# A change to a kernel

A Trainium2 kernel in Tile. Each change is traced through the code before it is run; then its result is given, and at the end why.

## The inputs

From the reference program:

~~~python
D_MODEL = 1024
BATCH = 1
SEQ = 512
DEPTH = 2
DEC_BATCH = 8
DEC_SEQ = 8
PAST_LEN = 4096
PAGE_SIZE = 128
N_AB = (DEPTH + 1) // 2
N_C = DEPTH // 2
RMS_EPS = 1e-6
LN_EPS = 1e-5
RET_HEADS = 4
RET_DK = 128
RET_DV = 128
RET_WIDTH = RET_HEADS * RET_DV
RET_CHUNK = 128
ROPE_BASE = 10000.0
GM_GROUPS = 4
GM_GROUP_DIM = 128
GM_WIDTH = GM_GROUPS * GM_GROUP_DIM
GM_CHUNK = 128
AB_SPLITS = [RET_HEADS * RET_DK, 2 * RET_HEADS * RET_DK, 2 * RET_HEADS * RET_DK + RET_WIDTH,
             2 * RET_HEADS * RET_DK + 2 * RET_WIDTH, 2 * RET_HEADS * RET_DK + 2 * RET_WIDTH + GM_WIDTH]
AB_IN = 2 * RET_HEADS * RET_DK + 2 * RET_WIDTH + 2 * GM_WIDTH
AB_OUT = RET_WIDTH + GM_WIDTH
SWA_HEADS = 16
SWA_KV_HEADS = 2
SWA_HD = 64
SWA_GROUP = SWA_HEADS // SWA_KV_HEADS
WINDOW = 128
SWA_SPLITS = [SWA_HEADS * SWA_HD, (SWA_HEADS + SWA_KV_HEADS) * SWA_HD]
SWA_IN = (SWA_HEADS + 2 * SWA_KV_HEADS) * SWA_HD
SWA_OUT = SWA_HEADS * SWA_HD
D_FF = 4 * D_MODEL
def setup_inputs(seed: int = 0) -> dict:
    key = jax.random.key(seed)
    ks = jax.random.split(key, 24)
    f32 = jnp.float32
    nrm = lambda k, shape, scale: jax.random.normal(k, shape, f32) * scale
    return {
        "x_prompt": nrm(ks[0], (BATCH, SEQ, D_MODEL), 1.0),
        "x_sample": nrm(ks[1], (DEC_BATCH, DEC_SEQ, D_MODEL), 1.0),
        "state_ret": nrm(ks[2], (N_AB, DEC_BATCH, RET_HEADS, RET_DK, RET_DV), 1.0),
        "cache_swa_k": nrm(ks[3], (N_C, DEC_BATCH, WINDOW, SWA_KV_HEADS, SWA_HD), 1.0),
        "cache_swa_v": nrm(ks[4], (N_C, DEC_BATCH, WINDOW, SWA_KV_HEADS, SWA_HD), 1.0),
        "norm_mix": 1.0 + nrm(ks[5], (DEPTH, D_MODEL), 0.05),
        "norm_mlp": 1.0 + nrm(ks[6], (DEPTH, D_MODEL), 0.05),
        "norm_final": 1.0 + nrm(ks[7], (D_MODEL,), 0.05),
        "ab_w_in": nrm(ks[8], (N_AB, D_MODEL, AB_IN), D_MODEL ** -0.5),
        "ab_w_s": nrm(ks[9], (N_AB, GM_GROUPS, GM_CHUNK, GM_CHUNK), GM_CHUNK ** -0.5),
        "ab_b_s": 1.0 + nrm(ks[10], (N_AB, GM_GROUPS, GM_CHUNK), 0.1),
        "ab_ln_g": 1.0 + nrm(ks[11], (N_AB, GM_GROUPS, GM_GROUP_DIM), 0.05),
        "ab_ln_b": nrm(ks[12], (N_AB, GM_GROUPS, GM_GROUP_DIM), 0.05),
        "ab_w_o": nrm(ks[13], (N_AB, AB_OUT, D_MODEL), AB_OUT ** -0.5),
        "swa_w_qkv": nrm(ks[14], (N_C, D_MODEL, SWA_IN), D_MODEL ** -0.5),
        "swa_b_qkv": nrm(ks[15], (N_C, SWA_IN), 0.02),
        "swa_sinks": nrm(ks[16], (N_C, SWA_HEADS), 0.5),
        "swa_w_o": nrm(ks[17], (N_C, SWA_OUT, D_MODEL), SWA_OUT ** -0.5),
        "swa_b_o": nrm(ks[18], (N_C, D_MODEL), 0.02),
        "mlp_w_up": nrm(ks[19], (DEPTH, D_MODEL, D_FF), D_MODEL ** -0.5),
        "mlp_w_down": nrm(ks[20], (DEPTH, D_FF, D_MODEL), D_FF ** -0.5),
    }
def setup_inputs(seed=0):
    import zlib
    import numpy as np
    out = dict(_drawn_inputs(seed))
    spreads = {}
    factors = {'swa_sinks': 8.0, 'swa_b_o': 4.74}
    for name, (base, spread) in spreads.items():
        noise = np.random.default_rng([zlib.crc32(name.encode()), seed]).standard_normal(out[name].shape)
        drawn = base * np.exp(spread * noise) if base else spread * noise
        out[name] = __import__('jax').numpy.asarray(drawn.astype(out[name].dtype))
    for name, factor in factors.items():
        out[name] = (out[name] * factor).astype(out[name].dtype)
    return out
~~~

## The kernel

This version passes the check below. Parts that the changes do not touch are left out, as marked.

~~~python
from contextlib import ExitStack
import numpy as np
import concourse.bacc as bacc
import concourse.bass as bass
import concourse.tile as tile
from concourse import mybir
from concourse.bass_utils import run_bass_kernel_spmd
from concourse._compat import with_exitstack
F32 = mybir.dt.float32
F32R = mybir.dt.float32r
AF = mybir.ActivationFunctionType
ALU = mybir.AluOpType
AX = mybir.AxisListType
PSUM = bass.MemoryType.PSUM
P = 128
D = 1024
KC = D // P
NP = 512
NS = 64
T = NP + NS
TH = T // 2
NB = NP // P
DB = 8
DL = 8
NH = 4
W = 128
FB = 16
PAST = 4096
SCALE_R = 128 ** -0.5
SCALE_S = 64 ** -0.5
RMS_EPS = 1e-6
# ... lines 32 to 37 stand in the diff
def consts0():
    out, where = [], {}
    def put(name, a):
        a = np.asarray(a, np.float32)
        full = np.zeros((P, a.shape[1]), np.float32)
        full[: a.shape[0]] = a
        where[name] = (sum(x.shape[1] for x in out), a.shape[1])
        out.append(full)
    inv = (10000.0 ** (-np.arange(64, dtype=np.float64) / 64)).astype(np.float32)
    pos = np.concatenate([np.arange(NP), np.tile(PAST + np.arange(DL), DB)]).astype(np.float32)
    ang = inv[:, None] * pos[None, :]
    c, s = np.cos(ang), np.sin(ang)
    rot = np.stack([np.concatenate([c, c]), np.concatenate([s, -s])])
# ... lines 51 to 53 left out
    put("dec", np.concatenate(
        [np.where(diff >= 0, pow_g(h, np.maximum(diff, 0)), 0) * sc for h in range(NH)], axis=1))
    row = [np.concatenate([pow_g(h, i + 1), np.tile(pow_g(h, np.arange(DL) + 1.0), DB)]) * sc for h in range(NH)]
    put("qdec", np.broadcast_to(np.concatenate(row), (P, NH * (P + NS))))
    put("kdec", np.stack([pow_g(h, P - 1 - i) for h in range(NH)], axis=1))
    t = np.arange(NS)
    put("kdecs", np.stack([pow_g(h, DL - 1 - t % DL) for h in range(NH)], axis=1))
    ds = t[None, :] % DL - t[:, None] % DL
    same = (t[None, :] // DL == t[:, None] // DL) & (ds >= 0)
# ... lines 63 to 66 left out
    return np.concatenate(out, axis=1), where, rot.astype(np.float32)
def consts1():
# ... lines 69 to 71 left out
    band = (rel >= 0) & (rel <= W)
    l = np.arange(P)[:, None] % DL
    w = np.arange(P)[None, :]
    cache = (W + l - w >= 0) & (W + l - w <= W)
    t = np.arange(NS)[None, :]
    parts, where, off = [], {}, 0
    new = np.concatenate([(t // DL == b) & (t % DL <= l) for b in range(DB)], axis=1)
    for name, a in (("band", band), ("cache", cache), ("new", new)):
        where[name] = (off, a.shape[1])
        off += a.shape[1]
        parts.append(np.where(a, 0.0, MINF).astype(np.float32))
    return np.concatenate(parts, axis=1), where
C0, C0W, ROT = consts0()
C1, C1W = consts1()
COL = {"mix0": 0, "mlp0": 8, "mix1": 16, "mlp1": 24, "fin": 32, "b_o": 40, "b_qkv": 48, "sink_s": 58}
NCOL = 59
@with_exitstack
def hybrid_step(ctx: ExitStack, tc: tile.TileContext, a, o):
    nc = tc.nc
    keep = ctx.enter_context(tc.tile_pool(name="keep", bufs=1))
    wp = ctx.enter_context(tc.tile_pool(name="wp", bufs=3))
    ps = ctx.enter_context(tc.tile_pool(name="ps", bufs=2, space=PSUM))
    def halves(ap):
        return ap.rearrange("p (a b) -> p a b", a=2)
    def acc_tile(name="acc"):
        t = ps.tile([P, 2, 512], F32, name=name, tag="acc", bufs=2)
# ... lines 98 to 110 stand in the diff
                            pattern=[[-1, P]], channel_multiplier=1)
    ones_d = keep.tile([P, P], F32, name="ones_d")
    nc.gpsimd.memset(ones_d, 1.0 / D)
# ... lines 114 to 120 stand in the diff
        lo = wp.tile([P, 1024], F32R, name="wlo", tag="wlo", bufs=3)
        nc.vector.tensor_tensor(out=lo, in0=raw, in1=hi.bitcast(F32), op=ALU.subtract)
        return hi, lo
    def gemm(srcs, xs):
        acc, view = acc_tile()
        n = len(xs)
        for pi, src in enumerate(srcs):
            hi, lo = piece(src)
            for kk in range(8):
                k = pi * 8 + kk
                xh, xl = xs[k]
                ws = slice(kk * P, (kk + 1) * P)
                for si, (w_, x_) in enumerate(((hi, xh), (hi, xl), (lo, xh))):
                    for hf in range(2):
                        nc.tensor.matmul(acc[:, hf, 0:TH], lhsT=w_[:, ws], rhs=x_[:, hf * TH:(hf + 1) * TH],
                                         start=(k == 0 and si == 0), stop=(k == n - 1 and si == 2))
        return view
# ... lines 138 to 152 stand in the diff
        return out
# ... lines 154 to 167 stand in the diff
                lo = keep.tile([P, T], F32R, name="xlo", tag="xlo", bufs=8)
                nc.scalar.activation(out=hi, in_=h[c], func=AF.Copy, scale=g)
                nc.vector.scalar_tensor_tensor(out=lo, in0=h[c], scalar=g, in1=hi.bitcast(F32),
# ... lines 171 to 183 stand in the diff
            nc.vector.tensor_tensor(out=hv, in0=view, in1=hv, op=ALU.add)
        else:
# ... lines 186 to 196 stand in the diff
                    hi = mp.tile([P, T], F32R, name="ahi", tag="ahi", bufs=FB)
                    lo = mp.tile([P, T], F32R, name="alo", tag="alo", bufs=FB)
                    sq = mp.tile([P, T], F32, name="asq", tag="asq")
                    nc.scalar.activation(out=hi, in_=t, func=AF.Square)
                    nc.scalar.activation(out=sq, in_=t, func=AF.Square)
                    nc.gpsimd.tensor_tensor(out=lo, in0=sq, in1=hi.bitcast(F32), op=ALU.subtract)
                    acts.append((hi, lo))
                for dc in range(KC):
                    view = gemm([w_down[fb, dc, 0], w_down[fb, dc, 1]], acts)
                    add_residual(dc, view)
                    if fb == 1:
# ... lines 208 to 225 stand in the diff
                                    in1=con("tris")[0:NS, None, :].broadcast_to([NS, NH, NS]), op=ALU.mult)
            ones_v = mp.tile([P, P], F32, name="ones_v", bufs=1)
# ... lines 228 to 239 stand in the diff
            def keep_out(k, src):
                hi = mp.tile([P, T], F32R, name="ohi", tag="w", bufs=NW)
                lo = mp.tile([P, T], F32R, name="olo", tag="w", bufs=NW)
                split(mp, src, hi, lo)
                outs[k] = (hi, lo)
            def rotary(view, out):
                t1 = mp.tile([P, T], F32, name="t1", tag="w", bufs=NW)
                t2 = mp.tile([P, T], F32, name="t2", tag="w", bufs=NW)
                nc.vector.tensor_tensor(out=halves(t1), in0=view, in1=halves(cosr), op=ALU.mult)
                nc.vector.tensor_tensor(out=halves(t2[0:64]), in0=view[64:128], in1=halves(sinr[64:128]), op=ALU.mult)
                nc.vector.tensor_tensor(out=halves(t2[64:128]), in0=view[0:64], in1=halves(sinr[0:64]), op=ALU.mult)
                nc.gpsimd.tensor_tensor(out=out, in0=t1, in1=t2, op=ALU.add)
            def to_tokens(src):
                tp, tq = m_tile("tp"), m_tile("tq")
                for n in range(NB):
                    nc.tensor.transpose(out=tp[:, n * P:(n + 1) * P], in_=src[:, n * P:(n + 1) * P], identity=ident)
                nc.tensor.transpose(out=tq[0:NS, 0:P], in_=src[:, NP:T], identity=ident)
                return tp, tq
            def retention(hd):
                gk = float(pow_g(hd, P))
# ... lines 260 to 266 stand in the diff
                kT = mp.tile([P, T], F32, name="kT", tag="w", bufs=NW)
                rotary(view, kT)
                tp, tq = to_tokens(vz)
                vt = mp.tile([P, NB, P], F32, name="vt", tag="w", bufs=NW)
                nc.scalar.copy(out=vt, in_=tp)
                vs = mp.tile([NS, P], F32, name="vs", tag="vs")
                nc.scalar.copy(out=vs, in_=tq[0:NS, 0:P])
                vm = mp.tile([NS, DB, P], F32, name="vm", bufs=1)
                nc.gpsimd.tensor_tensor(out=vm, in0=vs[:, None, :].broadcast_to([NS, DB, P]),
                                        in1=con("blk")[0:NS, :, None].broadcast_to([NS, DB, P]), op=ALU.mult)
                view = gemm([a["w_in"][hd]], xs)
                qT = mp.tile([P, T], F32, name="qT", tag="w", bufs=NW)
                rotary(view, qT)
                tp, tq = to_tokens(kT)
                kt = mp.tile([P, NB, P], F32, name="kt", tag="w", bufs=NW)
                nc.scalar.activation(out=kt, in_=tp, func=AF.Copy, scale=con("kdec")[:, hd:hd + 1])
                ks = mp.tile([NS, P], F32, name="ks", tag="ks")
                nc.scalar.activation(out=ks, in_=tq[0:NS, 0:P], func=AF.Copy, scale=con("kdecs")[0:NS, hd:hd + 1])
                qd = mp.tile([P, T], F32, name="qd", tag="w", bufs=NW)
                dec = con("qdec")[:, hd * (P + NS):(hd + 1) * (P + NS)]
                nc.gpsimd.tensor_tensor(out=qd[:, 0:NP].rearrange("p (n i) -> p n i", n=NB),
                                        in0=qT[:, 0:NP].rearrange("p (n i) -> p n i", n=NB),
                                        in1=dec[:, None, 0:P].broadcast_to([P, NB, P]), op=ALU.mult)
                nc.gpsimd.tensor_tensor(out=qd[:, NP:T], in0=qT[:, NP:T], in1=dec[:, P:P + NS], op=ALU.mult)
                view_g = gemm([a["w_in"][12 + hd]], xs)
                kv = m_tile("kv")
# ... lines 293 to 311 left out
                nc.vector.tensor_tensor(out=sds, in0=scs[0:NS, 0:NS], in1=con("decs")[0:NS, hd * NS:(hd + 1) * NS],
                                        op=ALU.mult)
                oT = mp.tile([P, T], F32, name="oT", tag="w", bufs=NW)
                op_ = m_tile("op")
                for n in range(NB):
                    s_ = slice(n * P, (n + 1) * P)
                    nc.tensor.matmul(op_[:, s_], lhsT=vt[:, n, :], rhs=sd[:, n, :], start=True, stop=(n == 0))
                    if n > 0:
                        nc.tensor.matmul(op_[:, s_], lhsT=st[:, n - 1, :], rhs=qd[:, s_], start=False, stop=True)
                nc.scalar.copy(out=oT[:, 0:NP], in_=op_)
                os_ = m_tile("os")
                nc.tensor.matmul(os_[:, 0:NS], lhsT=vs, rhs=sds, start=True, stop=False)
                for b in range(DB):
                    nc.tensor.matmul(os_[:, b * DL:(b + 1) * DL], lhsT=s0[:, b, :],
                                     rhs=qd[:, NP + b * DL:NP + (b + 1) * DL], start=False, stop=(b == DB - 1))
                nc.scalar.copy(out=oT[:, NP:T], in_=os_[:, 0:NS])
                for hf in range(2):
                    kvs = m_tile("kvs")
                    nc.tensor.matmul(kvs, lhsT=ks, rhs=vm[:, hf * 4:(hf + 1) * 4, :], start=True, stop=True)
                    nc.vector.scalar_tensor_tensor(out=s0[:, hf * 4:(hf + 1) * 4, :].rearrange("p b v -> p (b v)"),
                                                   in0=s0[:, hf * 4:(hf + 1) * 4, :].rearrange("p b v -> p (b v)"),
                                                   scalar=g8, in1=kvs, op0=ALU.mult, op1=ALU.add)
                nc.sync.dma_start(out=o["ret_s"][:, hd].rearrange("b d v -> d b v"), in_=s0)
                gz = mp.tile([P, T], F32, name="gz", tag="w", bufs=NW)
                nc.vector.tensor_tensor(out=halves(gz), in0=view_g, in1=rv, op=ALU.mult)
# ... lines 337 to 348 stand in the diff
            def gmlp(g):
                view = gemm([a["w_in"][20 + g]], xs)
                gz = mp.tile([P, T], F32, name="gvz", tag="w", bufs=NW)
                nc.vector.tensor_tensor(out=halves(gz), in0=view, in1=rv, op=ALU.mult)
                nc.scalar.activation(out=gz, in_=gz, func=AF.Gelu)
                view_u = gemm([a["w_in"][16 + g]], xs)
                tp, tq = to_tokens(gz)
                blocks = [(P, tp[:, n * P:(n + 1) * P]) for n in range(NB)] + [(NS, tq[0:NS, 0:P])]
                mv = mp.tile([P, NB + 1, 2], F32, name="mv", tag="mv")
                nc.gpsimd.memset(mv, 1.0)
                for n, (rows_, src) in enumerate(blocks):
                    bst = mp.tile([P, 6], F32, name="bst", tag="bst", bufs=4)
                    nc.vector.bn_stats(out=bst[0:rows_], in_=src)
                    nc.vector.bn_aggr(out=mv[0:rows_, n, :], in_=bst[0:rows_])
                var = mv[:, :, 1]
                rl = mp.tile([P, NB + 1], F32, name="rl", tag="rl")
                newton_rsqrt(mp, var, [P, NB + 1], eps_l, LN_EPS, "rl", rl)
                gvn = mp.tile([P, NB + 1, P], F32, name="gvn", tag="gvn")
                for n, (rows_, src) in enumerate(blocks):
                    nc.vector.tensor_scalar(out=gvn[0:rows_, n, :], in0=src, scalar1=mv[0:rows_, n, 0:1],
                                            scalar2=rl[0:rows_, n:n + 1], op0=ALU.subtract, op1=ALU.mult)
                gs = slice(g * P, (g + 1) * P)
                for rows_, ns_ in ((P, slice(0, NB)), (NS, slice(NB, NB + 1))):
                    k = ns_.stop - ns_.start
                    v_ = gvn[0:rows_, ns_, :]
                    nc.gpsimd.tensor_tensor(out=v_, in0=v_, in1=ln_g[0:rows_, None, gs].broadcast_to([rows_, k, P]),
                                            op=ALU.mult)
                    nc.gpsimd.tensor_tensor(out=v_, in0=v_, in1=ln_b[0:rows_, None, gs].broadcast_to([rows_, k, P]),
                                            op=ALU.add)
                nc.sync.dma_start(out=o["gm"][:, gs], in_=gvn[0:NS, NB, :])
                gu = mp.tile([P, T], F32, name="gu", tag="w", bufs=NW)
                nc.vector.tensor_tensor(out=halves(gu), in0=view_u, in1=rv, op=ALU.mult)
                nc.scalar.activation(out=gu, in_=gu, func=AF.Gelu)
                mx, mxs = m_tile("mx"), m_tile("mxs")
                for n in range(NB):
                    nc.tensor.matmul(mx[:, n * P:(n + 1) * P], lhsT=gvn[:, n, :], rhs=wst[:, g, :],
                                     start=True, stop=True)
                nc.tensor.matmul(mxs[:, 0:NS], lhsT=gvn[0:NS, NB, :], rhs=ws8[:, g, :], start=True, stop=True)
                om = mp.tile([P, T], F32, name="om", tag="w", bufs=NW)
                nc.vector.tensor_tensor(out=om[:, 0:NP].rearrange("p (n i) -> p n i", n=NB),
                                        in0=mx.rearrange("p (n i) -> p n i", n=NB),
                                        in1=b_s[:, None, gs].broadcast_to([P, NB, P]), op=ALU.add)
                nc.vector.tensor_tensor(out=om[:, NP:T].rearrange("p (b l) -> p b l", b=DB),
                                        in0=mxs[:, 0:NS].rearrange("p (b l) -> p b l", b=DB),
                                        in1=b_s[:, None, g * P:g * P + DL].broadcast_to([P, DB, DL]), op=ALU.add)
                nc.gpsimd.tensor_tensor(out=gu, in0=gu, in1=om, op=ALU.mult)
                keep_out(4 + g, gu)
            for i in range(NH):
                retention(i)
            for i in range(NH):
                gmlp(i)
            for dc in range(KC):
                view = gemm([a["w_o0"][dc]], outs)
                add_residual(dc, view)
                nxt.chunk(dc)
# ... lines 404 to 416 stand in the diff
                off, wd = C1W[name]
                return cst[:, off:off + wd]
# ... lines 419 to 438 stand in the diff
            for n in range(NB):
                nc.tensor.transpose(out=tp[:, n * P:(n + 1) * P], in_=vT[:, n * P:(n + 1) * P], identity=ident)
            nc.tensor.transpose(out=tq[0:NS, 0:P], in_=vT[:, NP:T], identity=ident)
            nc.tensor.transpose(out=tq[0:NS, P:2 * P], in_=kT[:, NP:T], identity=ident)
            nc.tensor.transpose(out=tq[:, 2 * P:3 * P], in_=kT[:, NP - P:NP], identity=ident)
            vt = mp.tile([P, NB, P], F32, name="vt1", bufs=1)
            nc.scalar.copy(out=vt, in_=tp)
            kvs = mp.tile([NS, 2, P], F32, name="kvs1", bufs=1)
            nc.vector.tensor_copy(out=kvs, in_=tq[0:NS, 0:2 * P])
            klast = mp.tile([P, P], F32, name="klast", bufs=1)
            nc.vector.tensor_copy(out=klast, in_=tq[:, 2 * P:3 * P])
            vs = kvs[:, 0, :]
# ... lines 451 to 498 stand in the diff
                for np_ in range(2):
                    tp = m_tile("tpp")
                    first = 1 if np_ == 0 else 0
                    for i in range(first, 4):
                        n, half = 2 * np_ + i // 2, i % 2
                        nc.tensor.transpose(out=tp[:, i * P:(i + 1) * P], in_=s[:, n, half * P:(half + 1) * P],
                                            identity=ident)
                    dst = pT[:, 2 * np_:2 * np_ + 2].rearrange("p n h i -> p (n h i)")
                    if np_ == 0:
                        nc.scalar.copy(out=dst[:, P:512], in_=tp[:, P:512])
                    else:
                        nc.vector.tensor_copy(out=dst, in_=tp)
                return pT
            def attend(c, q):
                ss = [attend_head(c, kv, q) for kv in range(2)]
                pts = [transpose_p(s) for s in ss]
                op_ = m_tile("op1")
                for n in range(NB):
                    for half in range(0 if n else 1, 2):
                        for kv in range(2):
                            nc.tensor.matmul(op_[kv * 64:(kv + 1) * 64, n * P:(n + 1) * P],
                                             lhsT=vt[:, n - 1 + half, kv * 64:(kv + 1) * 64],
                                             rhs=pts[kv][:, n, half, :],
                                             start=(half == 1 and n == 0) or (half == 0), stop=(half == 1),
                                             skip_group_check=True)
                hi, lo = outs[c]
                nc.scalar.copy(out=hi[:, 0:NP], in_=op_)
                nc.vector.tensor_tensor(out=lo[:, 0:NP], in0=op_, in1=hi.bitcast(F32)[:, 0:NP], op=ALU.subtract)
# ... lines 527 to 540 stand in the diff
                    spv = sp[:, 0:384].rearrange("p (b w) -> p b w", b=2)
                    nc.vector.tensor_tensor(out=s[:, :, 0:W], in0=spv[:, :, 0:W],
                                            in1=con("cache")[:, None, :].broadcast_to([P, 2, W]), op=ALU.add)
# ... lines 544 to 550 stand in the diff
                        nc.tensor.transpose(out=tp[0:NS, i * 256 + P:(i + 1) * 256], in_=s[:, i, P:192],
                                            identity=ident)
                    pT = mp.tile([P, 2, 2, P], F32, name="pTS", tag="pTS")
                    tv = tp.rearrange("p (b h i) -> p b h i", b=2, h=2)
                    nc.vector.tensor_copy(out=pT[:, :, 0, :], in_=tv[:, :, 0, :])
# ... lines 556 to 573 stand in the diff
                    nc.vector.tensor_tensor(out=lo[:, NP:T], in0=os_[:, c, :], in1=hi.bitcast(F32)[:, NP:T],
# ... lines 575 to 582 stand in the diff
            attend_samples()
            attend(*pending.pop())
            for dc in range(KC):
                view = gemm([a["w_o1"][dc]], outs)
                add_residual(dc, view, cols[:, COL["b_o"] + dc:COL["b_o"] + dc + 1])
# ... lines 588 to 612 stand in the diff
    "ret_s": (DB, NH, P, P),
    "gm": (NS, 512),
    "ck_p": (P, P),
    "cv_p": (P, P),
    "ck_s": (DB, W, P),
    "cv_s": (DB, W, P),
}
def layouts(i):
    def chunks(w):
        r, c = w.shape
        return w.reshape(r // P, P, c // P, P).transpose(2, 1, 0, 3)
    def down(w):
        return w.reshape(2, 2, 8, P, KC, P).transpose(0, 4, 1, 3, 2, 5)
    def cols(v):
        return v.reshape(-1, P).T
    x = np.concatenate([i["x_prompt"][0], i["x_sample"].reshape(NS, D)])
    wq = i["swa_w_qkv"][0]
    wq = np.concatenate([wq[:, :D].reshape(D, 2, 8, 64).transpose(0, 2, 1, 3).reshape(D, D), wq[:, D:]], axis=1)
# ... lines 631 to 634 left out
    sinks = i["swa_sinks"][0]
    out = {
# ... lines 637 to 645 left out
        "ws8": np.tile(ws[:, :DL, :DL].transpose(2, 0, 1), (DB, 1, DB)),
# ... lines 647 to 680 left out
~~~

## The check

Each version is built for the chip and then run in the instruction-level simulator with its race detector on. The run must end, and the outputs must be finite and agree with the reference within bounds. A version can fail by a data race, a semaphore race, a deadlock, NaN or inf, wrong values, a read of memory that it has not written, or a refusal by the build. The simulator fills memory that was never written with NaN and refuses most reads of bytes that still belong to an earlier tile. Tile gives a tile its slot at its first write; tiles of one tag take their slots in the order in which the code first writes them, while other ready work may be reordered; a deadlock over slots is found when the kernel is built.

## Change 1, to the kernel above

~~~diff
--- before.py
+++ after.py
@@ -32,6 +32,7 @@
 LN_EPS = 1e-5
 MINF = -1e30
 NW = 23
+NK = 8
 LOG_G = np.log1p(-np.exp2(-5.0 - np.arange(NH, dtype=np.float32))).astype(np.float32)
 def pow_g(h, e):
     return np.exp(LOG_G[h] * np.asarray(e, np.float32)).astype(np.float32)
@@ -98,13 +99,13 @@
         return t, t[:, :, 0:TH]
     def m_tile(name="m"):
         return ps.tile([P, 512], F32, name=name, tag="m", bufs=4)
+    cols = keep.tile([P, NCOL], F32, name="cols")
+    nc.scalar.dma_start(out=cols, in_=a["cols"])
     h = []
     for c in range(KC):
         t = keep.tile([P, T], F32, name=f"h{c}")
-        (nc.sync if c % 2 == 0 else nc.scalar).dma_start(out=t, in_=a["xT"][c])
+        nc.sync.dma_start(out=t, in_=a["xT"][c])
         h.append(t)
-    cols = keep.tile([P, NCOL], F32, name="cols")
-    nc.sync.dma_start(out=cols, in_=a["cols"])
     ident = keep.tile([P, P], F32, name="ident")
     nc.gpsimd.memset(ident, 0.0)
     nc.gpsimd.affine_select(out=ident, in_=ident, compare_op=ALU.not_equal, fill=1.0, base=0,
@@ -114,7 +115,7 @@
     eps_r = keep.tile([P, 1], F32, name="eps_r")
     nc.gpsimd.memset(eps_r, RMS_EPS)
     def piece(src):
-        raw = wp.tile([P, 1024], F32, name="raw", tag="raw", bufs=4)
+        raw = wp.tile([P, 1024], F32, name="raw", tag="raw", bufs=3)
         nc.sync.dma_start(out=raw, in_=src.rearrange("p k c -> p (k c)"))
         hi = wp.tile([P, 1024], F32R, name="whi", tag="whi", bufs=3)
         nc.scalar.copy(out=hi, in_=raw)
@@ -138,15 +139,20 @@
     def split(pool, src, hi, lo):
         nc.scalar.copy(out=hi, in_=src)
         nc.vector.tensor_tensor(out=lo, in0=src, in1=hi.bitcast(F32), op=ALU.subtract)
+    def mean_rsqrt(ones, sq, out):
+        ms = [m_tile("ms") for _ in range(2)]
+        for hf in range(2):
+            nc.tensor.matmul(ms[hf][:, 0:TH], lhsT=ones, rhs=sq[:, hf * TH:(hf + 1) * TH], start=True, stop=True)
+        x = keep.tile([P, T], F32, name="msx", tag="ks", bufs=NK)
+        for hf in range(2):
+            nc.scalar.copy(out=x[:, hf * TH:(hf + 1) * TH], in_=ms[hf][:, 0:TH])
+        newton_rsqrt(keep, x, [P, T], eps_r, RMS_EPS, "ks", out)
     def newton_rsqrt(pool, ms, shape, eps_col, eps, tag, out):
-        r0 = pool.tile(shape, F32, name="rs0", tag=tag + "a")
-        x = pool.tile(shape, F32, name="rsx", tag=tag + "b")
-        r0v, xv, outv = r0, x, out
-        if len(ms.shape) == 3 and len(shape) == 2:
-            r0v, xv, outv = halves(r0), halves(x), halves(out)
-        nc.scalar.activation(out=r0v, in_=ms, func=AF.Abs_reciprocal_sqrt, bias=eps_col)
-        nc.vector.tensor_scalar(out=xv, in0=ms, scalar1=eps, scalar2=None, op0=ALU.add)
-        nc.vector.tensor_tensor(out=x, in0=x, in1=r0, op=ALU.mult)
+        bufs = NK if pool is keep else 2
+        r0 = pool.tile(shape, F32, name="rs0", tag=tag, bufs=bufs)
+        x = pool.tile(shape, F32, name="rsx", tag=tag, bufs=bufs)
+        nc.scalar.activation(out=r0, in_=ms, func=AF.Abs_reciprocal_sqrt, bias=eps_col)
+        nc.vector.scalar_tensor_tensor(out=x, in0=ms, scalar=eps, in1=r0, op0=ALU.add, op1=ALU.mult)
         nc.vector.tensor_tensor(out=x, in0=x, in1=r0, op=ALU.mult)
         nc.vector.tensor_scalar(out=x, in0=x, scalar1=-0.5, scalar2=1.5, op0=ALU.mult, op1=ALU.add)
         nc.vector.tensor_tensor(out=out, in0=x, in1=r0, op=ALU.mult)
@@ -154,14 +160,18 @@
     class Norm:
         def __init__(self, gcol, prep=True):
             self.gcol, self.prep, self.xs = gcol, prep, []
-            self.ssq = keep.tile([P, T], F32, name="ssq", tag="ssq", bufs=2)
+            self.ssq = keep.tile([P, T], F32, name="ssq", tag="ks", bufs=NK)
         def chunk(self, c):
+            self.operands(c)
+            self.square(c)
+        def square(self, c):
             if c == 0:
                 nc.scalar.activation(out=self.ssq, in_=h[c], func=AF.Square)
             else:
-                sq = keep.tile([P, T], F32, name="sq", tag="sq", bufs=2)
+                sq = keep.tile([P, T], F32, name="sq", tag="ks", bufs=NK)
                 nc.scalar.activation(out=sq, in_=h[c], func=AF.Square)
                 nc.gpsimd.tensor_tensor(out=self.ssq, in0=self.ssq, in1=sq, op=ALU.add)
+        def operands(self, c):
             if self.prep:
                 g = cols[:, self.gcol + c:self.gcol + c + 1]
                 hi = keep.tile([P, T], F32R, name="xhi", tag="xhi", bufs=8)
@@ -171,13 +181,9 @@
                                                op0=ALU.mult, op1=ALU.subtract)
                 self.xs.append((hi, lo))
         def finish(self):
-            acc, view = acc_tile("ms")
-            for hf in range(2):
-                nc.tensor.matmul(acc[:, hf, 0:TH], lhsT=ones_d, rhs=self.ssq[:, hf * TH:(hf + 1) * TH],
-                                 start=True, stop=True)
-            self.rstd = keep.tile([P, T], F32, name="rstd", tag="rstd", bufs=2)
-            newton_rsqrt(keep, view, [P, T], eps_r, RMS_EPS, "rs", self.rstd)
-            return self
+            self.rstd = keep.tile([P, T], F32, name="rstd", tag="ks", bufs=NK)
+            mean_rsqrt(ones_d, self.ssq, self.rstd)
+            return halves(self.rstd)
     def add_residual(dc, view, bias=None):
         hv = halves(h[dc])
         if bias is None:
@@ -186,11 +192,12 @@
             nc.vector.scalar_tensor_tensor(out=hv, in0=view, scalar=bias, in1=hv, op0=ALU.add, op1=ALU.add)
     def mlp(norm, w_up, w_down, nxt):
         with tc.tile_pool(name="mlp", bufs=2) as mp:
-            rv = halves(norm.rstd)
+            rv = None
             for fb in range(2):
                 acts = []
                 for fc in range(FB):
                     view = gemm([w_up[fb * FB + fc]], norm.xs)
+                    rv = norm.finish() if rv is None else rv
                     t = mp.tile([P, T], F32, name="t", tag="t")
                     nc.vector.scalar_tensor_tensor(out=halves(t), in0=view, scalar=0.0, in1=rv,
                                                    op0=ALU.max, op1=ALU.mult)
@@ -208,18 +215,22 @@
                         nxt.chunk(dc)
     def mixer0(norm, nxt):
         with tc.tile_pool(name="mx0", bufs=2) as mp:
+            xs = norm.xs
+            view_v0 = gemm([a["w_in"][8]], xs)
+            for c in range(KC):
+                norm.square(c)
             cst = mp.tile([P, C0.shape[1]], F32, name="cst", bufs=1)
-            nc.scalar.dma_start(out=cst, in_=a["c0"])
+            nc.sync.dma_start(out=cst, in_=a["c0"])
             def con(name):
                 off, wd = C0W[name]
                 return cst[:, off:off + wd]
             rows = mp.tile([P, 3 * 512], F32, name="rows", bufs=1)
-            nc.scalar.dma_start(out=rows, in_=a["rows"].partition_broadcast(P))
+            nc.sync.dma_start(out=rows, in_=a["rows"].partition_broadcast(P))
             ln_g, ln_b, b_s = (rows[:, i * 512:(i + 1) * 512] for i in range(3))
             wst = mp.tile([P, NH, P], F32, name="wst", bufs=1)
-            nc.scalar.dma_start(out=wst, in_=a["wst"])
+            nc.sync.dma_start(out=wst, in_=a["wst"])
             ws8 = mp.tile([NS, NH, NS], F32, name="ws8", bufs=1)
-            nc.scalar.dma_start(out=ws8, in_=a["ws8"])
+            nc.sync.dma_start(out=ws8, in_=a["ws8"])
             nc.gpsimd.tensor_tensor(out=wst, in0=wst, in1=con("tri")[:, None, :].broadcast_to([P, NH, P]),
                                     op=ALU.mult)
             nc.gpsimd.tensor_tensor(out=ws8, in0=ws8,
@@ -228,12 +239,12 @@
             nc.gpsimd.memset(ones_v, 1.0 / P)
             eps_l = mp.tile([P, 1], F32, name="eps_l", bufs=1)
             nc.gpsimd.memset(eps_l, LN_EPS)
-            xs, rstd = norm.xs, norm.rstd
-            rv = halves(rstd)
+            rv = norm.finish()
+            rstd = norm.rstd
             cosr = mp.tile([P, T], F32, name="cosr", bufs=1)
             sinr = mp.tile([P, T], F32, name="sinr", bufs=1)
-            nc.scalar.dma_start(out=cosr, in_=a["rot"][0])
-            nc.scalar.dma_start(out=sinr, in_=a["rot"][1])
+            nc.sync.dma_start(out=cosr, in_=a["rot"][0])
+            nc.sync.dma_start(out=sinr, in_=a["rot"][1])
             nc.vector.tensor_tensor(out=cosr, in0=cosr, in1=rstd, op=ALU.mult)
             nc.vector.tensor_tensor(out=sinr, in0=sinr, in1=rstd, op=ALU.mult)
             outs = [None] * KC
@@ -260,7 +271,7 @@
                 g8 = float(pow_g(hd, DL))
                 s0 = mp.tile([P, DB, P], F32, name="s0", tag="s0")
                 nc.sync.dma_start(out=s0, in_=a["s0"][hd])
-                view = gemm([a["w_in"][8 + hd]], xs)
+                view = gemm([a["w_in"][8 + hd]], xs) if hd else view_v0
                 vz = mp.tile([P, T], F32, name="vz", tag="w", bufs=NW)
                 nc.vector.tensor_tensor(out=halves(vz), in0=view, in1=rv, op=ALU.mult)
                 view = gemm([a["w_in"][4 + hd]], xs)
@@ -337,12 +348,8 @@
                 nc.scalar.activation(out=gz, in_=gz, func=AF.Silu)
                 osq = mp.tile([P, T], F32, name="osq", tag="w", bufs=NW)
                 nc.scalar.activation(out=osq, in_=oT, func=AF.Square)
-                acc, mv = acc_tile("mso")
-                for hf in range(2):
-                    nc.tensor.matmul(acc[:, hf, 0:TH], lhsT=ones_v, rhs=osq[:, hf * TH:(hf + 1) * TH],
-                                     start=True, stop=True)
                 ro = mp.tile([P, T], F32, name="ro", tag="w", bufs=NW)
-                newton_rsqrt(keep, mv, [P, T], eps_r, RMS_EPS, "rs", ro)
+                mean_rsqrt(ones_v, osq, ro)
                 nc.gpsimd.tensor_tensor(out=gz, in0=gz, in1=oT, op=ALU.mult)
                 nc.vector.tensor_tensor(out=gz, in0=gz, in1=ro, op=ALU.mult)
                 keep_out(hd, gz)
@@ -404,13 +411,9 @@
     def mixer1(norm, nxt):
         with tc.tile_pool(name="mx1", bufs=2) as mp:
             cst = mp.tile([P, C1.shape[1]], F32, name="cst1", bufs=1)
-            nc.scalar.dma_start(out=cst, in_=a["c1"])
+            nc.sync.dma_start(out=cst, in_=a["c1"])
             sinks = mp.tile([P, 16], F32, name="sinks", bufs=1)
-            nc.scalar.dma_start(out=sinks, in_=a["sinks"].partition_broadcast(P))
-            ck = mp.tile([P, DB, W], F32, name="ck", bufs=1)
-            nc.scalar.dma_start(out=ck, in_=a["ckT"])
-            cv = mp.tile([P, DB, P], F32, name="cv", bufs=1)
-            nc.scalar.dma_start(out=cv, in_=a["cache_v"].rearrange("b w c -> w b c"))
+            nc.sync.dma_start(out=sinks, in_=a["sinks"].partition_broadcast(P))
             nc.sync.dma_start(out=o["ck_s"][:, 0:W - DL, :], in_=a["cache_k"][:, DL:W, :])
             nc.sync.dma_start(out=o["cv_s"][:, 0:W - DL, :], in_=a["cache_v"][:, DL:W, :])
             def con(name):
@@ -419,20 +422,33 @@
             bq = cols[:, COL["b_qkv"]:COL["b_qkv"] + 10]
             bq8 = mp.tile([P, KC], F32, name="bq8", bufs=1)
             nc.vector.tensor_scalar(out=bq8, in0=bq[:, 0:KC], scalar1=SCALE_S, scalar2=None, op0=ALU.mult)
-            xs, rstd = norm.xs, norm.rstd
-            rv = halves(rstd)
+            xs = norm.xs
             def project(j, scale, bias, out=None, samp=None):
                 view = gemm([a["w_qkv"][j]], xs)
+                if j == KC:
+                    norm.rv = norm.finish()
+                rv = norm.rv
                 z = mp.tile([P, T], F32, name="z", tag="z")
                 nc.vector.tensor_tensor(out=halves(z), in0=view, in1=rv, op=ALU.mult)
                 if samp is None:
                     nc.scalar.activation(out=out, in_=z, func=AF.Identity, bias=bias, scale=scale)
                 else:
-                    nc.scalar.activation(out=out, in_=z[:, 0:NP], func=AF.Identity, bias=bias, scale=scale)
                     nc.scalar.activation(out=samp, in_=z[:, NP:T].rearrange("p (b l) -> p b l", b=DB),
                                          func=AF.Identity, bias=bias, scale=scale)
+                    nc.scalar.activation(out=z[:, 0:NP], in_=z[:, 0:NP], func=AF.Identity, bias=bias, scale=scale)
+                return z[:, 0:NP]
             kT = mp.tile([P, T], F32, name="kT1", bufs=1)
             project(8, 1.0, bq[:, 8:9], kT)
+            kst = [[mp.tile([P, NP], F32R, name=f"k{part}{kv}", bufs=1) for part in "hl"] for kv in range(2)]
+            for kv in range(2):
+                kr = slice(kv * 64, (kv + 1) * 64)
+                for half in range(2):
+                    ds_ = slice(half * 64, (half + 1) * 64)
+                    nc.scalar.copy(out=kst[kv][0][ds_], in_=kT[kr, 0:NP])
+                own = kst[kv][0].bitcast(F32)
+                for half in range(2):
+                    ds_ = slice(half * 64, (half + 1) * 64)
+                    nc.vector.tensor_tensor(out=kst[kv][1][ds_], in0=kT[kr, 0:NP], in1=own[kr], op=ALU.subtract)
             vT = mp.tile([P, T], F32, name="vT1", tag="z")
             project(9, 1.0, bq[:, 9:10], vT)
             tp, tq = m_tile("tp1"), m_tile("tq1")
@@ -451,48 +467,52 @@
             nc.sync.dma_start(out=o["ck_p"], in_=klast)
             nc.sync.dma_start(out=o["cv_p"], in_=vt[:, NB - 1, :])
             for b in range(DB):
-                nc.scalar.dma_start(out=o["ck_s"][b, W - DL:W, :], in_=kvs[b * DL:(b + 1) * DL, 1, :])
-                nc.scalar.dma_start(out=o["cv_s"][b, W - DL:W, :], in_=kvs[b * DL:(b + 1) * DL, 0, :])
+                nc.sync.dma_start(out=o["ck_s"][b, W - DL:W, :], in_=kvs[b * DL:(b + 1) * DL, 1, :])
+                nc.sync.dma_start(out=o["cv_s"][b, W - DL:W, :], in_=kvs[b * DL:(b + 1) * DL, 0, :])
             qs = mp.tile([P, DB, KC, DL], F32, name="qs", bufs=1)
             outs = [(mp.tile([P, T], F32R, name="ohi", tag="ohi", bufs=KC),
                      mp.tile([P, T], F32R, name="olo", tag="olo", bufs=KC)) for _ in range(KC)]
-            def softmax(s, cnt, width, sink, tag):
-                m = mp.tile([P, cnt], F32, name="smax", tag=tag + "m")
-                nc.vector.tensor_reduce(out=m, in_=s, axis=AX.X, op=ALU.max)
-                nm = mp.tile([P, cnt], F32, name="nmax", tag=tag + "n")
-                nc.vector.tensor_scalar(out=nm, in0=m, scalar1=sink, scalar2=-1.0, op0=ALU.max, op1=ALU.mult)
-                den = mp.tile([P, cnt], F32, name="den", tag=tag + "d")
-                for n in range(cnt):
-                    nc.scalar.activation(out=s[:, n, :], in_=s[:, n, :], func=AF.Exp, bias=nm[:, n:n + 1],
+            def softmax(s, m, cuts, sink, tag, eng):
+                cnt = len(cuts)
+                nm = mp.tile([P, cnt], F32, name="nmax", tag=tag + "n", bufs=3)
+                nc.vector.tensor_scalar(out=nm, in0=m, scalar1=-1.0, scalar2=None, op0=ALU.mult)
+                den = mp.tile([P, cnt], F32, name="den", tag=tag + "d", bufs=3)
+                for n, cut in enumerate(cuts):
+                    nc.scalar.activation(out=s[:, n, cut:], in_=s[:, n, cut:], func=AF.Exp, bias=nm[:, n:n + 1],
                                          accum_out=den[:, n:n + 1])
-                es = mp.tile([P, cnt], F32, name="es", tag=tag + "e")
+                es = mp.tile([P, cnt], F32, name="es", tag=tag + "e", bufs=3)
                 nc.scalar.activation(out=es, in_=nm, func=AF.Exp, bias=sink)
                 nc.vector.tensor_tensor(out=den, in0=den, in1=es, op=ALU.add)
                 nc.vector.reciprocal(out=den, in_=den)
-                for n in range(cnt):
-                    nc.vector.tensor_scalar(out=s[:, n, :], in0=s[:, n, :], scalar1=den[:, n:n + 1], scalar2=None,
-                                            op0=ALU.mult)
+                lo = 0
+                while lo < cnt:
+                    hi = lo + 1
+                    while hi < cnt and cuts[hi] == cuts[lo]:
+                        hi += 1
+                    v_ = s[:, lo:hi, cuts[lo]:]
+                    eng.tensor_tensor(out=v_, in0=v_, in1=den[:, lo:hi, None].broadcast_to(list(v_.shape)), op=ALU.mult)
+                    lo = hi
             def attend_head(c, kv, q):
-                rs = slice(kv * 64, (kv + 1) * 64)
-                s = mp.tile([P, NB, 2 * P], F32, name="s", tag="s", bufs=2)
+                hd = kv * 8 + c
+                sink = sinks[:, hd:hd + 1]
+                s = mp.tile([P, NB, 2 * P], F32, name="s", tag="s", bufs=3)
+                m = mp.tile([P, NB], F32, name="smax", tag="smm", bufs=3)
                 for np_ in range(2):
                     sp = m_tile("sp")
                     for i in range(2):
                         n = 2 * np_ + i
                         lo = max(0, n - 1) * P
                         wd = P if n == 0 else 2 * P
-                        nc.tensor.matmul(sp[:, i * 256 + 256 - wd:(i + 1) * 256], lhsT=q[rs, n * P:(n + 1) * P],
-                                         rhs=kT[rs, lo:lo + wd], start=True, stop=True)
-                    if np_ == 0:
-                        nc.gpsimd.memset(s[:, 0, 0:P], MINF)
-                        nc.vector.tensor_tensor(out=s[:, 0, P:2 * P], in0=sp[:, P:2 * P], in1=con("band")[:, P:2 * P],
-                                                op=ALU.add)
-                        nc.vector.tensor_tensor(out=s[:, 1, :], in0=sp[:, 256:512], in1=con("band"), op=ALU.add)
-                    else:
-                        nc.vector.tensor_tensor(out=s[:, 2:4, :], in0=sp.rearrange("p (n j) -> p n j", n=2),
-                                                in1=con("band")[:, None, :].broadcast_to([P, 2, 256]), op=ALU.add)
-                hd = kv * 8 + c
-                softmax(s, NB, 2 * P, sinks[:, hd:hd + 1], "sm")
+                        for part in range(2):
+                            nc.tensor.matmul(sp[:, i * 256 + 256 - wd:(i + 1) * 256], lhsT=q[kv][:, n * P:(n + 1) * P],
+                                             rhs=kst[kv][part][:, lo:lo + wd], start=(part == 0), stop=(part == 1))
+                    for i in range(2):
+                        n = 2 * np_ + i
+                        cut = P if n == 0 else 0
+                        nc.vector.tensor_tensor_reduce(out=s[:, n, cut:], in0=sp[:, i * 256 + cut:(i + 1) * 256],
+                                                       in1=con("band")[:, cut:], scale=1.0, scalar=sink,
+                                                       op0=ALU.add, op1=ALU.max, accum_out=m[:, n:n + 1])
+                softmax(s, m, [P if n == 0 else 0 for n in range(NB)], sink, "sm", nc.gpsimd)
                 return s
             def transpose_p(s):
                 pT = mp.tile([P, NB, 2, P], F32, name="pT", tag="pT", bufs=2)
@@ -527,14 +547,20 @@
             def attend_samples():
                 os_ = mp.tile([P, KC, NS], F32, name="osamp", bufs=1)
                 for bp in range(4):
-                    s = mp.tile([P, 2, 192], F32, name="sS", tag="s", bufs=2)
+                    ck = mp.tile([P, 2, W], F32, name="ck", tag="ck")
+                    nc.sync.dma_start(out=ck, in_=a["ckT"][:, 2 * bp:2 * bp + 2])
+                    cv = mp.tile([P, 2, P], F32, name="cv", tag="cv")
+                    nc.sync.dma_start(out=cv, in_=a["cache_v"][2 * bp:2 * bp + 2].rearrange("b w c -> w b c"))
+                    s = mp.tile([P, 2, 192], F32, name="sS", tag="s", bufs=3)
+                    m = mp.tile([P, 2], F32, name="smaxS", tag="smmS")
+                    sink = cols[:, COL["sink_s"]:COL["sink_s"] + 1]
                     sp = m_tile("spS")
                     for i in range(2):
                         b = 2 * bp + i
                         for kv in range(2):
                             rs = slice(kv * 64, (kv + 1) * 64)
                             q = qs[rs, b].rearrange("p g l -> p (g l)")
-                            nc.tensor.matmul(sp[rs, i * 192:i * 192 + W], lhsT=q, rhs=ck[rs, b, :],
+                            nc.tensor.matmul(sp[rs, i * 192:i * 192 + W], lhsT=q, rhs=ck[rs, i, :],
                                              start=True, stop=True, skip_group_check=True)
                             nc.tensor.matmul(sp[rs, i * 192 + W:(i + 1) * 192], lhsT=q, rhs=kT[rs, NP:T],
                                              start=True, stop=True, skip_group_check=True)
@@ -544,7 +570,9 @@
                     nc.vector.tensor_tensor(out=s[:, :, W:192], in0=spv[:, :, W:192],
                                             in1=con("new")[:, bp * 128:(bp + 1) * 128].rearrange(
                                                 "p (b t) -> p b t", b=2), op=ALU.add)
-                    softmax(s, 2, 192, cols[:, COL["sink_s"]:COL["sink_s"] + 1], "sS")
+                    nc.vector.tensor_reduce(out=m, in_=s, axis=AX.X, op=ALU.max)
+                    nc.vector.tensor_scalar(out=m, in0=m, scalar1=sink, scalar2=None, op0=ALU.max)
+                    softmax(s, m, [0, 0], sink, "sS", nc.gpsimd)
                     tp = m_tile("tpS")
                     for i in range(2):
                         nc.tensor.transpose(out=tp[:, i * 256:i * 256 + P], in_=s[:, i, 0:P], identity=ident)
@@ -556,18 +584,16 @@
                     nc.scalar.copy(out=pT[0:NS, :, 1, :], in_=tv[0:NS, :, 1, :])
                     op_ = m_tile("opS")
                     for i in range(2):
-                        b = 2 * bp + i
-                        nc.tensor.matmul(op_[:, i * P:(i + 1) * P], lhsT=cv[:, b, :], rhs=pT[:, i, 0, :],
-                                         start=True, stop=False)
-                        nc.tensor.matmul(op_[:, i * P:(i + 1) * P], lhsT=vs, rhs=pT[0:NS, i, 1, :],
-                                         start=False, stop=True)
-                    for kv in range(2):
-                        rs = slice(kv * 64, (kv + 1) * 64)
-                        for i in range(2):
-                            b = 2 * bp + i
-                            nc.vector.tensor_copy(
-                                out=os_[rs, :, b * DL:(b + 1) * DL],
-                                in_=op_[rs, i * P + kv * 64:i * P + (kv + 1) * 64].rearrange("p (g l) -> p g l", g=KC))
+                        for part in range(2):
+                            for kv in range(2):
+                                rs = slice(kv * 64, (kv + 1) * 64)
+                                nc.tensor.matmul(op_[rs, i * 64:(i + 1) * 64],
+                                                 lhsT=vs[:, rs] if part else cv[:, i, rs],
+                                                 rhs=pT[0:NS, i, 1, rs] if part else pT[:, i, 0, rs],
+                                                 start=(part == 0), stop=(part == 1), skip_group_check=True)
+                    nc.vector.tensor_copy(
+                        out=os_[:, :, bp * 16:(bp + 1) * 16].rearrange("p g (b l) -> p b g l", b=2),
+                        in_=op_[:, 0:P].rearrange("p (b g l) -> p b g l", b=2, g=KC))
                 for c in range(KC):
                     hi, lo = outs[c]
                     nc.scalar.copy(out=hi[:, NP:T], in_=os_[:, c, :])
@@ -575,8 +601,12 @@
                                             op=ALU.subtract)
             pending = []
             for c in range(KC):
-                q = mp.tile([P, NP], F32, name="q", tag="q", bufs=3)
-                project(c, SCALE_S, bq8[:, c:c + 1], q, qs[:, :, c, :])
+                qf = project(c, SCALE_S, bq8[:, c:c + 1], None, qs[:, :, c, :])
+                q = [mp.tile([P, NP], F32R, name=f"q{kv}", tag=f"q{kv}", bufs=2) for kv in range(2)]
+                for kv in range(2):
+                    rs, other = slice(kv * 64, (kv + 1) * 64), slice(64 - kv * 64, 128 - kv * 64)
+                    nc.scalar.copy(out=q[kv][rs], in_=qf[rs])
+                    nc.gpsimd.tensor_tensor(out=q[kv][other], in0=qf[rs], in1=q[kv].bitcast(F32)[rs], op=ALU.subtract)
                 if pending:
                     attend(*pending.pop())
                 pending.append((c, q))
@@ -588,25 +618,21 @@
                 nxt.chunk(dc)
     n_mix0 = Norm(COL["mix0"])
     for c in range(KC):
-        n_mix0.chunk(c)
-    n_mix0.finish()
+        n_mix0.operands(c)
     n_mlp0 = Norm(COL["mlp0"])
     mixer0(n_mix0, n_mlp0)
-    n_mlp0.finish()
     n_mix1 = Norm(COL["mix1"])
     mlp(n_mlp0, a["w_up0"], a["w_dn0"], n_mix1)
-    n_mix1.finish()
     n_mlp1 = Norm(COL["mlp1"])
     mixer1(n_mix1, n_mlp1)
-    n_mlp1.finish()
     n_fin = Norm(COL["fin"], prep=False)
     mlp(n_mlp1, a["w_up1"], a["w_dn1"], n_fin)
     n_fin.finish()
     for c in range(KC):
-        y = keep.tile([P, T], F32, name="y", tag="sq", bufs=2)
+        y = keep.tile([P, T], F32, name="y", tag="ks", bufs=NK)
         nc.vector.scalar_tensor_tensor(out=y, in0=h[c], scalar=cols[:, COL["fin"] + c:COL["fin"] + c + 1],
                                        in1=n_fin.rstd, op0=ALU.mult, op1=ALU.mult)
-        (nc.sync if c % 2 == 0 else nc.scalar).dma_start(out=o["yT"][c], in_=y)
+        nc.sync.dma_start(out=o["yT"][c], in_=y)
 OUTS = {
     "yT": (KC, P, T),
     "ret_p": (NH, P, P),
~~~

### Trace

1. Hunks in order.
- `NK = 8`, a buffer count for the new tag "ks" of pool `keep`.
- `cols` is loaded first, and the `h` loads all go on `nc.sync`.
- `raw` goes from 4 slots to 3.
- `mean_rsqrt` is new: two "m" PSUM tiles, `msx` on "ks". `newton_rsqrt` takes both temporaries from `tag`, with `bufs = NK if pool is keep else 2`.
- `Norm`: `ssq`, `sq` and `rstd` move to "ks". `chunk` is split into `operands` and `square`. `finish` calls `mean_rsqrt`.
- `mlp` calls `finish` after its first gemm. `mixer0` runs head 0's gemm first, then the squares, then `finish`.
- Loads move from the scalar to the sync queue. `view_v0` serves head 0. Retention's mean uses `mean_rsqrt`.
- `mixer1`: `ck`/`cv` become per pair, `kst` holds split keys, `project` finishes the norm at j = 8, softmax and scores are rewritten, `s` gets 3 slots, sample outputs are packed by 64 columns, `q` becomes two F32R tiles.
- Driver: `finish` calls dropped except the last, and `y` goes on "ks".

2. `cols` and `h`. `cols` is written by a DMA before `operands` reads `cols[:, self.gcol + c:...]`. `ones_d` and `eps_r` are still written before any `mean_rsqrt`. Moving a DMA between queues leaves its tile dependencies in place. Closed.

3. Tag "ks" of `keep`, eight slots of 2304 B. Head of `mixer0`: `ssq` is written at c = 0, and `sq` at c = 1..7 dies after each Pool add. `finish` then first-writes `msx`, `rs0`, `rsx`, `rstd` in that order, so the live set with `ssq` is 5. `rstd` stays live through the gmlp blocks because `rv` reads it. Each retention head adds 3, giving 4. At the tail `n_mlp0.ssq` and one or two `sq` join. In `mlp` and `mixer1` the largest set is `ssq`, three temporaries, `rstd`, and at most some earlier tile. Eight slots suffice. The name "ks" also occurs in pool `mx0`, but slots are per pool. Closed for `keep`.

4. `newton_rsqrt` with another pool. Question: which callers pass something other than `keep`? `gmlp` does, on a line that no hunk touches:
`rl = mp.tile([P, NB + 1], F32, name="rl", tag="rl")`
`newton_rsqrt(mp, var, [P, NB + 1], eps_l, LN_EPS, "rl", rl)`.
Before the change the temporaries had tags `tag + "a"` and `tag + "b"`, that is "rla" and "rlb", apart from "rl". Now they read `r0 = pool.tile(shape, F32, name="rs0", tag=tag, bufs=bufs)` and `x = pool.tile(shape, F32, name="rsx", tag=tag, bufs=bufs)`, with `tag` = "rl" and `bufs` = 2. Pool `mx0` has `bufs=2`, so `rl` asks for 2 as well. Three tiles of one tag share two slots.

5. The first trip by hand, g = 0. Slots A and B of "rl" are empty.
- `nc.scalar.activation(out=r0, in_=ms, ...)` is the first write of `rs0`: slot A.
- `scalar_tensor_tensor(out=x, in0=ms, scalar=eps, in1=r0, ...)` is the first write of `rsx`: slot B.
- `tensor_tensor(out=x, in0=x, in1=r0, ...)` and the `tensor_scalar` on `x` work in place and need no slot.
- `nc.vector.tensor_tensor(out=out, in0=x, in1=r0, op=ALU.mult)` is the first write of `rl`. It needs a third slot. A is released only after the last reader of `rs0`, which is this instruction. B is released only after the last reader of `rsx`, which is also this instruction.
The instruction waits for a release that depends on itself. Could a slot given in tile() order save it? `rl` would take A, `rs0` B, and `rsx` would find none, with both others still to be used, so it would stick too. Reordering other ready work cannot help, since the three tiles are live together by data flow. This is a slot deadlock on every schedule.

6. Is the call reached? `for i in range(NH): gmlp(i)` in `mixer0` always runs. Shapes are legal: `var` is `mv[:, :, 1]`, [128, 5], matching `x` and `r0`. The removed three-dimensional branch is not needed, since `msx`, `rs0`, `rsx` and `out` are all flat there.

7. Would a space refusal come earlier? For `mixer1`, `keep` holds 18432 (`h`) + 36864 (`xhi`, `xlo`) + 18432 ("ks") + 512 + 512 + 256 + 32 = 75040 B. `wp` holds 9 × 4096 = 36864 B. `mx1`: `cst1` 3584, `sinks` and `bq8` 96, `kT1` 2304, `kst` 8192, `z` 4608, `vt1` 2048, `kvs1` 1024, `klast` 512, `qs` 2048, `ohi`/`olo` 36864, `s` 12288, `pT` 8192, `ck`/`cv` 4096, `pTS` 4096, `osamp` 2048, `q0`/`q1` 8192, small tiles at 32 B each about 736: 100928 B. The sum is 212832 B. The Trainium skill's SBUF size section gives 224 − 16, about 208 KiB, on trn2. It just fits, if small tiles pad to 32 B; a coarser padding would overflow. `mixer0` cannot be totalled, as lines are left out, but its own pool gains nothing except that "rla" and "rlb" vanish, and `wp` shrinks by 4096 B.

8. `view_v0`. It holds one of two "acc" slots until `vz` reads it. The squares and `finish` use "m" tiles, so no cycle arises, and the next gemm takes the other slot. `h` is not changed before the tail of `mixer0`, so the late squares read the right residual. Closed.

9. `mixer1` arithmetic. `q[kv]` has the high part on its own 64 rows and the low part on the other 64. `kst[kv][0]` and `[1]` carry key high and low on both halves, so K = 128 over two parts gives all four products. In `kst` the low part reads `own[kr]`, written by one of the two copies. `norm.rv` is set at j = 8, the first call made. `s[:, 0, 0:P]` is unwritten now; the softmax uses `cut` = 128 for n = 0, and `transpose_p` starts at `first = 1`, so those bytes are never read. Closed.

10. New operands. `tensor_tensor_reduce` has one PSUM input, `sp`, and one SBUF input, `con("band")`, within the skill's PSUM rule of one tensor input from PSUM. The Pool normalisation and `q` subtraction touch SBUF only. The subtraction writes 64 partitions offset from those it reads; the Trainium skill says each core works on its own 16 partitions and does not settle that operand form, so some doubt about a refusal stays here.

11. Sample output PSUM. For i = 0 and each `kv`, part 0 starts and part 1 stops before i = 1 starts in those columns' bank. The later start clears bits, not data, and no group is still open in the same quadrants. The output view [b, g, l] matches the queries' `p (g l)` order. Closed.

12. Weighing. The certain fault is in step 5: three simultaneously live tiles, `rl`, `rs0` and `rsx`, on tag "rl" with two slots. It is met while slots are being given out at build, before simulation. The near-full SBUF of step 7 and the Pool operands of step 10 are only possible faults and would show as a refusal. The forecast is a deadlock over slots in the first `gmlp`.

Verdict before the run: it deadlocks (chance of passing: 3 in 100).

### Result

The version deadlocked.

~~~text
DeadlockException: Deadlock detected!
Tile mv_2017 (needed by I-2018, InstMemset from kernel.py::365) is waiting for a slot of tag 'mv' (without tag= or offset=, a tile's tag is its name) of pool 'mx0' (bufs=2); all of that tag's slots are held by mv_1669, mv_1843.
Tile rl_1686 (needed by I-1693, InstTensorTensor from kernel.py::158) is waiting for a slot of tag 'rl' (without tag= or offset=, a tile's tag is its name) of pool 'mx0' (bufs=2); all of that tag's slots are held by rs0_1687, rsx_1688.
Tile acc_1897 (needed by I-1904, InstMatmult from kernel.py::136) is waiting for a slot of tag 'acc' (without tag= or offset=, a tile's tag is its name) of pool 'ps' (bufs=2); all of that tag's slots are held by acc_1723, acc_1781.
Tile whi_2132 (needed by I-2133, InstTensorCopy from kernel.py::121) is waiting for a slot of tag 'whi' (without tag= or offset=, a tile's tag is its name) of pool 'wp' (bufs=3); all of that tag's slots are held by whi_1900, whi_1958, whi_2074.
Tile raw_2370 (needed by I-2371, InstDMACopy from kernel.py::119) is waiting for a slot of tag 'raw' (without tag= or offset=, a tile's tag is its name) of pool 'wp' (bufs=3); all of that tag's slots are held by raw_2130, raw_2246, raw_2307.
If the tiles on a line above must be live at the same time, raise bufs= for their tag or give some of them another tag.
  line 692, in kernel: with tile.TileContext(nc) as tc:
~~~

## Trying a fix

Steps 4 and 5 found it: rl_1686, needed by I-1693, waits in pool 'mx0' (bufs=2) for slots held by rs0_1687 and rsx_1688. The mv, acc, whi and raw lines queue behind it. The temporaries need a tag apart from "rl"; the gmlp call supplies it and leaves "ks" alone.

~~~diff
--- before.py
+++ after.py
@@ -370,5 +370,5 @@
                 var = mv[:, :, 1]
                 rl = mp.tile([P, NB + 1], F32, name="rl", tag="rl")
-                newton_rsqrt(mp, var, [P, NB + 1], eps_l, LN_EPS, "rl", rl)
+                newton_rsqrt(mp, var, [P, NB + 1], eps_l, LN_EPS, "rlt", rl)
                 gvn = mp.tile([P, NB + 1, P], F32, name="gvn", tag="gvn")
                 for n, (rows_, src) in enumerate(blocks):
~~~

`rs0` and `rsx` take the two slots of "rlt", and `rl` has two of its own, so the last multiply can run and release both temporaries. The new tag adds two small slots to `mx0`, against four that "rla" and "rlb" used. The risk lies in what the deadlock hid: the Pool subtraction between partition halves, and the `tensor_tensor_reduce` scores. Each looks sound on the printed code, so a pass is likelier than not. Chance of passing: 77 in 100.

The patched version passed the check.

The pass confirms that separating the temporaries' tag from `rl` clears the deadlock, and that no hidden refusal or race stood behind it; the patched version was not run on a chip. For the check, the patch cures the fault and gives up no part of the change. A suffix restored inside `newton_rsqrt` for every caller was not run. It would also give `keep` a further tag of `NK` slots, at least 18432 B more, where the sum of step 7 leaves `mixer1` next to nothing.

## Why change 1 failed

A tile gets its slot at its first write, as the stated check says, and gives it back once all uses of it are over. That release rule is not in the stated check, but the message fits it. A tile whose first write is also the last reader of both slot holders can therefore get no slot. Before the change the suffixes gave the temporaries "rla" and "rlb", which left "rl" to the result.

On a chip. The build stops while the instructions are being ordered, so no program exists and nothing reaches a chip.

The trace in hindsight. Steps 4 and 5 decided it and hold. Step 3 is false where it says "the live set with `ssq` is 5": five tiles are drawn, but `ssq` is last read by the matmuls that feed `msx`, and `msx` is last read before `rstd` is written, so at most three of them are live by data flow. Its largest set for `mlp` and `mixer1` adds up the same tiles and overcounts in the same way. Its closing still holds. Step 8 is false where it says that the squares use "m" tiles: they write `ssq` and `sq`, which are "ks" tiles in SBUF, and only `finish` takes "m" tiles. Its closing holds too. The byte sum of step 7 recounts to 212832, within about 208 KiB. The patched version settles the doubts of steps 7 and 10 for the check: it builds with the same tiles in `mixer1` and the same offset Pool subtraction. The verdict did not rest on left-out lines.

To carry over. When a helper that makes temporaries stops adding a suffix to the tag it is given, look at every caller, untouched ones included, for a result tile in the same pool under that tag. Count the tiles live at the helper's last write against `bufs`.
